# A change to a kernel

A Trainium2 kernel in raw Bass. Each change is traced through the code before it is run; then its result is given, and at the end why.

## The inputs

From the reference program:

~~~python
D_MODEL = 1024
BATCH = 1
SEQ = 256
DEPTH = 2
N_A = DEPTH // 2
N_B = DEPTH - N_A
N_DENSE = (DEPTH + 1) // 2
N_MOE = DEPTH // 2
GLA_HEADS = 4
GLA_DK = D_MODEL // 2 // GLA_HEADS
GLA_DV = D_MODEL // GLA_HEADS
GLA_QK = GLA_HEADS * GLA_DK
GLA_V = GLA_HEADS * GLA_DV
GLA_GATE_RANK = 16
GLA_GATE_NORM = 16.0
GLA_CHUNK = 64
GLA_IN = 2 * GLA_QK + GLA_V + GLA_GATE_RANK + GLA_V
SB_HEADS = 8
SB_HEAD_DIM = D_MODEL // SB_HEADS
SB_BLOCK = 128
FFN_DIM = 2816
N_EXPERTS = 8
TOP_K = 2
EXPERT_DIM = 3584
RMS_EPS = 1e-6
HEAD_DIM = 64
A_HEADS = 16
A_WIDTH = A_HEADS * HEAD_DIM
DILATED_PAIRS = ((128, 1), (512, 4), (2048, 16))
B_HEADS = D_MODEL // (2 * HEAD_DIM)
B_QK_WIDTH = 2 * B_HEADS * HEAD_DIM
B_V_DIM = 2 * HEAD_DIM
B_WIDTH = B_HEADS * B_V_DIM
IN_WIDTHS = (A_WIDTH, A_WIDTH, A_WIDTH, A_WIDTH,
             B_QK_WIDTH, B_QK_WIDTH, B_WIDTH, B_WIDTH,
             D_MODEL, D_MODEL)
IN_TOTAL = sum(IN_WIDTHS)
ROPE_THETA = 500000.0
ROPE_DIM = HEAD_DIM // 4
def setup_inputs(seed=0):
    out = dict(first_inputs(seed))
    for name, value in second_inputs(seed + 1).items():
        if name != "x":
            out[name + "_2"] = value
    return out
def setup_inputs(seed=0):
    import zlib
    import numpy as np
    out = dict(_drawn_inputs(seed))
    spreads = {}
    factors = {'norm_w_2': 3.996, 'lambda_k1_2': 3.127, 'subln_w_2': 8.0}
    for name, (base, spread) in spreads.items():
        noise = np.random.default_rng([zlib.crc32(name.encode()), seed]).standard_normal(out[name].shape)
        drawn = base * np.exp(spread * noise) if base else spread * noise
        out[name] = jnp.asarray(drawn.astype(out[name].dtype))
    for name, factor in factors.items():
        out[name] = (out[name] * factor).astype(out[name].dtype)
    return out
~~~

## The kernel

This version passes the check below. Parts that the changes do not touch are left out, as marked.

~~~python
import math
from contextlib import ExitStack, nullcontext
import concourse.bass as bass
from concourse import mybir
F32 = mybir.dt.float32
F32R = mybir.dt.float32r
I32 = mybir.dt.int32
ALU = mybir.AluOpType
ACT = mybir.ActivationFunctionType
AX = mybir.AxisListType.X
P = 128
D = 1024
S = 256
TT = S // P
KC = D // P
EPS = 1e-6
SUB_EPS = 1e-5
GLA_H, GLA_DK, GLA_DV, GLA_C, GLA_RANK = 4, 128, 256, 64, 16
# ... lines 19 to 23 left out
N_EXPERTS, EXPERT_DIM = 8, 3584
N_PAIRS = N_EXPERTS // 2
FC = 256
FFN_STEPS = FFN_DIM // FC
MOE_STEPS = EXPERT_DIM // FC
CAP = P
FEW = P // 2
RANK_AT = (4, 0, 2, 5, 1, 6, 7, 3)
NARROW = (0, 2, 4, 7)
FEW_BY = {0: 24, 2: 24, 4: 24}
# ... lines 34 to 40 stand in the diff
SLOT = 4 * 512
SPLIT = 3
LINE = 512
# ... lines 44 to 60 stand in the diff
    C_AT[_name] = (_n, _w)
    _n += _w
N_CONST = _n
def room(ctx, nc, name, shape, dt=F32):
    tensor = ctx.enter_context(nc.sbuf_tensor(name, shape, dt))
    rest = -(-(-math.prod(shape[1:]) // 8) * 32) % LINE
# ... lines 67 to 72 stand in the diff
        self.base = 0
    def at(self, n):
        return self.base + n
    def close(self, n):
# ... lines 77 to 79 left out
        self.of = {}
# ... lines 81 to 92 left out
class Stream:
    def __init__(self, nc, ctx, prefix, high, low):
        self.nc, self.ctx, self.prefix, self.high, self.low = nc, ctx, prefix, high, low
        self.rounded = ctx.enter_context(nc.semaphore(prefix + "rounded"))
        self.split = ctx.enter_context(nc.semaphore(prefix + "split"))
# ... lines 98 to 100 left out
        self.landing = {}
        self.landed = {}
        self.last = {}
        self.tiles = []
        self.parts = {}
        self.issued = 0
        self.cursor = {"act": 0, "dve": 0}
        self.taken = 0
        self.slot = 0
        self.first_half = None
        self.unsplit = 0
    def splits(self, number):
        return number - self.unsplit
    def sem(self, slot):
        if slot not in self.landing:
            self.landing[slot] = self.ctx.enter_context(self.nc.semaphore(f"{self.prefix}landed_{slot}"))
            self.landed[slot] = 0
        return self.landing[slot]
    def plan(self, slots, parts_of):
        name, memory = slots[self.slot % len(slots)]
# ... lines 121 to 123 left out
        parts = parts_of(memory)
        self.parts[n] = (parts, self.last[name] + 1 if name in self.last else 0)
# ... lines 126 to 135 left out
    def issue_second(self, sync):
        (dst, src), = self.parts.pop(0)[0]
        sync.dma_start(dst[:, SECOND], src[:, SECOND]).then_inc(self.landing[self.tiles[0][1]], 16)
        self.issued = 1
    def issue(self, sync, splits=None, upto=None):
        splits = self.ahead() if splits is None else splits
        while self.issued < (upto or len(self.tiles)) and self.parts[self.issued][1] <= splits:
            parts, need = self.parts.pop(self.issued)
            if need:
                sync.wait_ge(self.split, self.splits(need))
            for dst, src in parts:
                sync.dma_start(dst, src).then_inc(self.landing[self.tiles[self.issued][1]], 16)
            self.issued += 1
    def round_tile(self, act, place, memory, landed, value, before, first_half=None):
        if first_half is not None:
            act.wait_ge(first_half, 16)
        else:
            act.wait_ge(landed, value)
        if before is not None:
            act.wait_ge(self.used, before)
        self.nc.scalar.activation(self.high[:, place, FIRST], memory[:, FIRST], ACT.Copy).then_inc(self.rounded_first, 1)
        if first_half is not None:
            act.wait_ge(landed, value)
        self.nc.scalar.activation(self.high[:, place, SECOND], memory[:, SECOND], ACT.Copy).then_inc(self.rounded, 1)
    def rest_of_tile(self, dve, place, memory, rounded):
# ... lines 161 to 164 left out
        self.nc.vector.tensor_tensor(self.low[:, place, SECOND], memory[:, SECOND], self.high[:, place, SECOND].bitcast(F32),
                                     ALU.subtract).then_inc(self.split, 1)
    def prepare(self, eng, who, upto):
        while self.cursor[who] < min(upto, self.ahead()):
            n = self.cursor[who]
            memory, name, value = self.tiles[n]
# ... lines 171 to 184 left out
def build(nc, I, out, stop=None, cap=CAP):
    with ExitStack() as ctx:
        K = Core()
        K.nc, K.I, K.ctx, K.cap = nc, I, ctx, cap
        K.block = ctx.enter_context(nc.Block())
        def sb(name, shape, dt=F32):
            return room(ctx, nc, name, shape, dt)
        K.h = sb("h", [P, TT, D])
        K.xT = (sb("xT_high", [P, KC, S], F32R), sb("xT_low", [P, KC, S], F32R))
        K.xn = sb("xn", [P, TT, D])
# ... lines 195 to 202 stand in the diff
        K.mm, K.evac_act, K.evac_dve = (Sem(nc, ctx, n) for n in ("matmul", "evac_act", "evac_dve"))
# ... lines 204 to 218 stand in the diff
            "roped", "roped_b", "qk_turned", "q_out", "k_out", "score", "masked", "exp", "weights", "turned", "pT", "values", "silu",
            "first_out", "lam_dot", "lam_exp", "lam", "chain", "chain_b", "values_out", "squared", "head_var", "head_std", "yb", "sigmoid",
            "product", "merged", "ya"):
            K.sems[n] = Sem(nc, ctx, n)
        K.hy = K.sems
        K.const = lambda name: K.consts[:, C_AT[name][0]:C_AT[name][0] + C_AT[name][1]]
        K.ident = K.const("ident")
        K.gains = K.const("gains")
        K.slots = [(i, K.ring[:, i, :]) for i in range(RING)]
        before_hybrid = ctx.enter_context(ExitStack())
        wide = room(before_hybrid, nc, "ring_wide", [P, RING_WIDE - RING, SLOT], F32)
        K.slots_wide = K.slots + [(RING + i, wide[:, i, :]) for i in range(RING_WIDE - RING)]
        K.put = nc.dram_tensor("expert_rows", (TT * S, D), F32).ap()
        K.s_put = ctx.enter_context(nc.semaphore("rows_put"))
# ... lines 233 to 245 left out
def load_inputs(K):
    with nullcontext(K.block) as block:
        @block.scalar
        def _(act):
            act.dma_start(K.consts[:, 0:P + N_GAINS], K.I["consts"][:, 0:P + N_GAINS]).then_inc(K.s_ident, 16)
        @block.sync
        def _(sync):
# ... lines 253 to 258 left out
            sync.dma_start(K.h[:, :, 512:D], x[:, :, 512:D]).then_inc(K.s_x1, 16)
            K.W.issue(sync, 0)
            sync.dma_start(K.consts[:, P + N_GAINS:], K.I["consts"][:, P + N_GAINS:]).then_inc(K.s_consts, 16)
def load_rows(K, sync):
    sync.dma_start(K.row_of_norm[:], K.I["ffn_norm_1"].partition_broadcast(P)).then_inc(K.s_rows, 16)
# ... lines 264 to 266 left out
    sync.dma_start(K.w_router[:], K.I["moe_w_router"][0].rearrange("(k p) n -> p k n", p=P)).then_inc(K.s_router, 16)
def start_turn(K):
    turn = Turn(K, [(K.gains[:, G_ATTN0:G_ATTN0 + KC], K.xT)], ((4, 5), (6, 7)), lambda n, t: (K.s_x1 if n else (K.s_x00, K.s_x01)[t], 16), (6, 7))
    with ExitStack() as ctx:
        warm = room(ctx, K.nc, "warm", [P, 3 * P], F32)
        s_warm = K.ctx.enter_context(K.nc.semaphore("warm_filled"))
        with nullcontext(K.block) as block:
# ... lines 274 to 294 left out
            def _(dve):
                K.nc.vector.memset(warm[:], 1.0).then_inc(s_warm, 1)
                dve.wait_ge(K.s_ident, 16)
                K.nc.vector.tensor_tensor(K.gains_twice[:], K.gains[:, G_LAST:G_LAST + KC], K.gains[:, G_HY0:G_HY0 + KC], ALU.mult).then_inc(K.s_twice, 1)
# ... lines 299 to 314 left out
def plan_proj(K, name, n, slots, head=False, given=0):
    at = list(range(K.W.taken, K.W.taken + given))
    at += [K.W.plan(slots, tile_parts(K.I[name][2 * j + half])) for j, half in tile_order(n, head)[given:]]
    return at[::2]
def step_order(n):
    order = [("guA", 0), ("guB", 0)]
# ... lines 321 to 325 left out
    I, wide = K.I, K.slots_wide
    K.t_gla = plan_proj(K, "gla_in_tiles", 6, wide, True)
    K.t_gla_out = plan_proj(K, "gla_out_tiles", 2, wide, True)
    K.t_ffn = {u: K.W.plan(wide, tile_parts(I["ffn_tiles"][i])) for i, u in enumerate(step_order(FFN_STEPS))}
    K.t_sb = [K.W.plan(wide, tile_parts(I["sb_in_tiles"][2 * SB_BLOCKS[j][0] + half])) for j, half in tile_order(6, True)]
    K.t_sb_out = plan_proj(K, "sb_out_tiles", 2, wide, True)
    K.t_moe = len(K.W.tiles)
# ... lines 333 to 339 left out
    def __init__(self, K, targets, banks, ready, second=None):
        self.K, self.targets, self.banks, self.ready, self.nt = K, targets, banks, ready, len(targets)
# ... lines 342 to 349 left out
    def part(self, n, j, t, pair=1):
# ... lines 351 to 360 left out
        K = self.K
# ... lines 362 to 371 left out
        K = self.K
        for j, (_, dst) in enumerate(self.targets):
# ... lines 374 to 384 left out
        K = self.K
# ... lines 386 to 397 left out
        K = self.K
# ... lines 399 to 410 left out
        self.K.nc.vector.scalar_tensor_tensor(out=self.K.stat[:, 0, :], in0=self.K.sums[:, 0, :], scalar=EPS * D, in1=self.K.sums[:, 1, :],
                                              op0=ALU.add, op1=ALU.add).then_inc(self.K.norm["var"].sem, 1)
# ... lines 413 to 417 left out
        self.K.nc.vector.reciprocal(self.K.rstd[:], self.K.stat[:, 1, :]).then_inc(self.K.norm["rstd"].sem, 1)
# ... lines 419 to 426 left out
        K = self.K
# ... lines 428 to 435 left out
        K = self.K
# ... lines 437 to 441 left out
        K = self.K
        self.wait(dve, "rowed", 2)
        K.nc.vector.tensor_scalar(K.h[:, 1, 0:512], K.h[:, 1, 0:512], K.rstd[:, 1:2], None, ALU.mult).then_inc(K.norm["scaled"].sem, 1)
        K.nc.vector.scalar_tensor_tensor(out=K.h[:, 1, 512:D], in0=K.h[:, 1, 512:D], scalar=K.rstd[:, 1:2], in1=self.row[:, 512:D],
                                         op0=ALU.mult, op1=ALU.mult).then_inc(K.norm["scaled"].sem, 1)
# ... lines 447 to 455 left out
        K = self.K
# ... lines 457 to 462 left out
        K = self.K
# ... lines 464 to 468 left out
        K, n = self.K, 0
# ... lines 470 to 485 left out
        K = self.K
# ... lines 487 to 489 left out
        K.nc.vector.tensor_tensor(K.rstd[:], K.stat[:, 3, :], K.rstd1[:], ALU.mult).then_inc(K.norm["rstd"].sem, 1)
# ... lines 491 to 503 left out
        K = self.K
# ... lines 505 to 509 left out
    first = [(0, 0), (1, 0), (0, 1), (1, 1)] if head else [(0, 0), (0, 1), (1, 0), (1, 1)]
    return first + [(j, half) for j in range(2, n) for half in range(2)]
def project(K, blocks, lhs, dst=None, head=None, tail=None, lhs_ready=(), target=lambda j: 0, between=None, begun=0):
    nc, W = K.nc, K.W
    n, first = len(blocks), W.taken
# ... lines 515 to 521 left out
    order = tile_order(n, head)
# ... lines 523 to 603 left out
def block_half(nc, bank, lhs, W, place, t, half, pe, number, turned=None, closed=False):
# ... lines 605 to 613 left out
def transposes(nc, K, bank, srcs, width=P):
# ... lines 615 to 617 left out
def gla(K, head):
    nc, W, B = K.nc, K.W, K.bank
    first, first_out = K.t_gla[0], K.t_gla_out[0]
    order = tile_order(6, True)
    assert first == W.taken == 0 and first_out == 12
    W.taken += 16
    with ExitStack() as ctx:
        def sb(name, shape):
            return room(ctx, nc, name, shape, F32)
        def sem(name):
            return K.ctx.enter_context(nc.semaphore(name))
# ... lines 629 to 639 left out
        rows = sb("gla_rstd_rows", [GLA_RANK, S])
# ... lines 641 to 652 left out
        flat = lambda x: x[:].rearrange("p h s -> p (h s)")
        two = lambda x, g: x[:, 2 * g:2 * g + 2, :].rearrange("p h s -> p (h s)")
        pair = lambda b: b[:].rearrange("p (h s) -> p h s", h=2)
# ... lines 656 to 660 left out
        tail = Turn(K, [(K.gains[:, G_FFN0:G_FFN0 + KC], K.xT)], ((4, 5), (6, 7)),
                    lambda n, t: ((K.evac_dve.sem, in_dve + 6 + n + 1) if t else (K.evac_act.sem, in_act + 6 + n + 1)))
# ... lines 663 to 667 left out
        stat = lambda row, g: hs[:, row, 4 * g:4 * g + 4]
# ... lines 669 to 701 left out
                        last = nc.tensor.matmul(B[5][0:GLA_RANK, t * P:(t + 1) * P], K.const("ones")[:, 0:GLA_RANK], diag[:, t, :], start=True, stop=True)
# ... lines 703 to 1042 left out
        ev.close(exp=2, z=1, ln=1, silu=2, values=4, oT_high=4, head_var=2, head_std=2, squared=8, score=2, qk_turned=4, yb=8, out=3,
                 chain=4, chain_b=2, turned=2, pT=2, masked=2, values_out=6, sigmoid=1, merged=4)
    return tail
def ffn(K, head):
    nc, W, B = K.nc, K.W, K.bank
    N, first = FFN_STEPS, W.taken
    W.taken += 3 * N
    number = K.t_ffn
    with ExitStack() as ctx:
# ... lines 1052 to 1058 left out
        tail = Turn(K, [(K.gains[:, G_KV:G_KV + KC], K.xT), (K.gains[:, G_ATTN1:G_ATTN1 + KC], K.xq)], ((4, 5), (6, 7)),
                    lambda n, t: (f["added"], first_added + 2 * n + t + 1))
        with nullcontext(K.block) as block:
# ... lines 1062 to 1154 left out
            def _(dve):
                def low_turned(c):
                    dve.wait_ge(f["high"], f.at("high", c + 1))
                    flat = [x[:, c % 2, :, :].rearrange("p f s -> p (f s)") for x in hT]
# ... lines 1159 to 1197 left out
def stick_breaking(K, head):
    nc, B, W = K.nc, K.bank, K.W
    W3 = 3 * P
    first, first_out = K.t_sb[0], K.t_sb_out[0]
    order, out_order = tile_order(6, True), tile_order(2, True)
    assert first == W.taken and first_out == first + 12
    W.taken += 16
    with ExitStack() as ctx:
        def sb(name, shape):
            return room(ctx, nc, name, shape, F32)
# ... lines 1208 to 1213 left out
        for u, slot in enumerate(turned_rows + K.slots_wide):
# ... lines 1215 to 1223 left out
        tail = Turn(K, [(K.gains[:, G_FFN1:G_FFN1 + KC], K.xT)], ((4, 5), (6, 7)),
                    lambda n, t: ((K.evac_dve.sem, in_dve + 6 + n + 1) if t else (K.evac_act.sem, in_act + 6 + n + 1)))
        VALUES_BANK = (4, 5, 6, 7)
        STAY_BANK = (4, 6, 6, 4)
        flat = lambda x, i: x[:, i % 2, :, :].rearrange("p h w -> p (h w)")
# ... lines 1229 to 1232 left out
        with nullcontext(K.block) as block:
# ... lines 1234 to 1287 left out
                        nc.tensor.matmul(b[:, 0:S], K.const("later"), m[:, 0:S], start=True, stop=True, skip_group_check=True)
                        nc.tensor.matmul(b[:, P:S], K.const("ones"), m[:, S:W3], start=False, stop=True, skip_group_check=True)
                        nc.tensor.matmul(b[:, S:W3], K.const("later"), m[:, S:W3], start=True, stop=True, skip_group_check=True).then_inc(e["stay"], 1)
# ... lines 1291 to 1436 left out
            def _(dve):
# ... lines 1438 to 1468 left out
                def o_low(i):
                    dve.wait_ge(e["oT_high"], e.at("oT_high", i + 1))
                    high, low = (x[:, 2 * i:2 * i + 2, :].rearrange("p h s -> p (h s)") for x in oT)
# ... lines 1472 to 1534 left out
                nc.vector.tensor_tensor(K.wr[1][:], K.w_router[:], K.wr[0][:].bitcast(F32), ALU.subtract).then_inc(K.s_wr_low, 1)
# ... lines 1536 to 1551 left out
def expert_tile(K, expert, kind, c):
    n = 3 * (c % MOE_STEPS) + ("guA", "guB", "dn").index(kind)
    return K.I["moe_tiles"][bass.ds(expert, 1), n].rearrange("e p n -> (e p) n")
class ExpertSems:
    def __init__(self, nc, ctx, prefix, stream, first, value, scattered_before, put=0, splits=None, free=None, hh_at=None, unsplit=None, memory=None):
        (self.sel, self.gath, self.xh, self.xg, self.silu, self.hid, self.tp, self.hh, self.hT, self.ya, self.yv, self.gps,
         self.gst, self.sc, self.add, self.half) = (
            ctx.enter_context(nc.semaphore(prefix + n)) for n in
            ("chosen", "gathered", "x_rounded", "x", "silu", "hidden", "hiddenT_psum", "hiddenT_rounded", "hiddenT", "y_act",
             "y_dve", "gateT_psum", "gateT", "scattered", "added", "y_half"))
        self.stream, self.first = stream, first
        self.value = value
        self.scattered_before = scattered_before
        self.put = put
        self.splits, self.free, self.hh_at, self.unsplit, self.memory = splits, free, hh_at, unsplit, memory
    def multiplied(self, m):
        return m - self.put if self.put else m
class Round:
    def __init__(self, few_by=None, lead=0, kinds=None):
        N = MOE_STEPS
# ... lines 1572 to 1582 left out
        self.at = {step: i for i, step in enumerate(self.seq)}
# ... lines 1584 to 1595 left out
def moe(K, head):
    nc, W, B = K.nc, K.W, K.bank
    E, N, PAIRS = N_EXPERTS, MOE_STEPS, N_PAIRS
    STEPS = 2 * N
    order = step_order(STEPS)
    PER = len(order)
    number = {u: i for i, u in enumerate(order)}
# ... lines 1603 to 1608 left out
    transfers = early + [u for u in range(PAIRS * PER + SPLIT) if u not in early]
    done, slot_of, previous = [0.0], [None] * len(transfers), [None] * len(transfers)
    for u in range(len(transfers)):
        done.append(done[-1] + (FEW_TILE if narrow_at(u) else WIDE_TILE))
# ... lines 1613 to 1620 stand in the diff
            slot = v - PAIRS * PER
        slot_of[u], previous[u] = slot, last_in.get(slot)
        last_in[slot] = u
        assert previous[u] is None or (previous[u] < u and all(transfers.index(w) < v for w in range(previous[u] + 1)))
    slot_at = lambda u: slot_of[u]
    with ExitStack() as ctx:
        def sb(name, shape, dt=F32):
            return room(ctx, nc, "moe_" + name, shape, dt)
# ... lines 1629 to 1638 stand in the diff
        place_of = ahead[:, 0]
        sel = sb("sel", [P, TT, 2 * P])
        selT = sb("selT", [P, S], F32R)
# ... lines 1642 to 1652 stand in the diff
        weighted = sb("sel_weighted", [P, TT, P])
        picked = weighted[:, :, 0:E * E].rearrange("p t (n e) -> p t n e", n=E)
        summed = sb("gate_summed", [P, S])
        rows = K.xn
        xg = K.xT
        sg = sb("silu", [P, 2, FC])
        hid = sb("hidden", [P, 2, FC])
        hT = (sb("hiddenT_high", [P, 2, 2 * P], F32R), sb("hiddenT_low", [P, 2, 2 * P], F32R))
# ... lines 1661 to 1669 stand in the diff
        for v in range(planned, EARLY):
            W.plan([slots[slot_at(early[v])]], tile_parts(expert_tile(K, 0, order[early[v]][0], rounds[0].seq[order[early[v]][1]][1])))
        runs = [None] * len(transfers)
        for v, u in enumerate(transfers):
            if v < EARLY:
                runs[u] = W.tiles[first + v]
                continue
            name, memory = slots[slot_at(u)]
# ... lines 1678 to 1691 stand in the diff
            n, u = over_tile(n, u)
            return n < PAIRS and rounds[n].narrow(order[u][1])
        split_tiles, last_at, made_splits, made_free = 0, {}, {}, {}
        for n in range(PAIRS + 1):
# ... lines 1696 to 1703 left out
        G = ExpertSems(nc, K.ctx, "moe_", W, first, lambda u, n: (W.landing[runs[n * PER + u][1]], runs[n * PER + u][2]), lambda m: False, PUT,
                       splits=lambda n, u: made_splits[over_tile(n, u)], free=lambda n, u: made_free[over_tile(n, u)], hh_at=lambda n, s: wide_steps[n * STEPS + s + 1], unsplit=narrow_tile, memory=lambda n, u: runs[n * PER + u][0])
        is_put = lambda pair: tuple(rounds[pair].place(pair, q) < PUT for q in range(2))
        slot_numbers = K.const("slots")
# ... lines 1708 to 1721 left out
        def few_gathered_act(act):
            act.wait_ge(few_gathered.sem, few_gathered.at(1))
            nc.scalar.activation(x_few.rearrange("p k n -> p (k n)"), B[2][:], ACT.Copy).then_inc(few_ready.sem, 1)
        def make_sel(dve, G, pair, slot_numbers, slot_of, first=False, r=plain):
            for t in range(TT):
                for q in range(1 if first else 2):
                    to, numbers = sel[:, t, q * P:(q + 1) * P], slot_numbers
                    if q and r.few:
                        to = to.rearrange("p (h n) -> p h n", h=2)
                        numbers = slot_numbers[:, 0:FEW].unsqueeze(1).broadcast_to([P, 2, FEW])
                    ins = nc.vector.tensor_scalar(to, numbers, slot_of[:, t, bass.ds(r.place(pair, q), 1)], None, ALU.is_equal)
                if t == 0 and first:
                    ins.then_inc(first_sel.sem, 1)
            ins.then_inc(G.sel, 1)
        GATHERED = (2, 3, 7, 6)
        def gather(pe, G, n, turned, width=2 * P, before=plain):
# ... lines 1738 to 1751 left out
        def gathered_act(act, G, n, narrow=False):
            for g, b in enumerate(GATHERED):
# ... lines 1754 to 1762 left out
                nc.scalar.activation(x_few[:, 2 * g:2 * g + 2, :], bank[:, :, P:P + FEW], ACT.Copy).then_inc(G.xh, 1)
# ... lines 1764 to 1791 left out
        def round_tile(act, G, n, u):
            at = G.first + u
            G.stream.round_tile(act, at % SPLIT, G.memory(n, u), *G.value(u % PER, n + u // PER), G.free(n, u))
# ... lines 1795 to 1799 left out
        def pe_run(pe, G, n, pair, first_step, late, put=(False, False), beside={}, r=plain):
            F = G.stream
# ... lines 1802 to 1869 left out
            def row_and_gate(q):
# ... lines 1871 to 1908 left out
        def act_run(act, G, n, last_tile, late, put=(False, False), beside={}, r=plain):
            def used(kind, s):
                return n * PER + (G.first + number[kind, s] + 1)
            def split(u):
# ... lines 1913 to 1982 left out
        def dve_run(dve, G, n, pair, last_tile, first_step, third_step, late, put=(False, False), rows_in={}, r=plain):
            def split(u):
# ... lines 1985 to 2001 left out
            for s in range(STEPS):
# ... lines 2003 to 2034 left out
                if put[q] and c == r.put_at[q]:
# ... lines 2036 to 2040 left out
                    else:
                        nc.vector.tensor_tensor(row_of[:, m:m + 1], B[7][:, 0:1], K.const("row_at")[:, 2:3], ALU.add).then_inc(G.gst, 1)
# ... lines 2043 to 2050 left out
        def rows_and_gates(dve):
# ... lines 2052 to 2055 left out
            flat = lambda x: x.rearrange("p t e -> p (t e)")
# ... lines 2057 to 2064 left out
        def place_experts(pool):
# ... lines 2066 to 2069 left out
            shape = [P, TT, E, E]
# ... lines 2071 to 2087 left out
        def add_rows(dve, k, t, half):
            dve.wait_ge(K.s_router, 16 + 32 * (k + 1))
            hv = K.h[:, t, half * 512:(half + 1) * 512]
            nc.vector.tensor_tensor(hv, stage[:, t, half * 512:(half + 1) * 512], hv, ALU.add).then_inc(summed_rows.sem, 1)
# ... lines 2092 to 2100 left out
        overflows = {}
        W.taken += PER
        with nullcontext(K.block) as block:
# ... lines 2104 to 2116 left out
            def _(sync):
                def load(pair, u, src):
                    memory, name, _ = runs[pair * PER + u]
                    if previous[pair * PER + u] is None:
                        sync.dma_start(memory, src).then_inc(W.landing[name], 16)
                        return
                    n, v = divmod(previous[pair * PER + u], PER)
                    if narrow_tile(n, v):
                        sync.wait_ge(W.used, first + n * PER + v + 1)
                    else:
                        sync.wait_ge(W.split, made_splits[n, v])
                    sync.dma_start(memory, src).then_inc(W.landing[name], 16)
                W.issue(sync, first + EARLY)
                sync.wait_ge(K.sems["head_var"].sem, experts_numbered)
                for pair in range(PAIRS):
                    placed_expert = [0 if m == 1 else sync.value_load(table[0:1, E + 1 + m:E + 2 + m], min_val=0, max_val=E - 1) for m in range(2 * pair, 2 * pair + 2)]
                    for v in range(pair * PER if pair else EARLY, (pair + 1) * PER):
                        u = transfers[v] - pair * PER
# ... lines 2135 to 2140 stand in the diff
                            if k:
                                sync.wait_ge(summed_rows.sem, summed_rows.at(2 * TT))
                            else:
                                sync.wait_ge(K.s_put, 16 * PUT)
                            for t in range(TT):
                                rows_at = (k * TT + t) * P
                                sync.dma_start(stage[:, t, :], K.put[rows_at:rows_at + P, :]).then_inc(K.s_router, 16)
# ... lines 2148 to 2202 left out
        W.tiles += [None] * (W.taken + 1 - len(W.tiles))
        for u in range(1, SPLIT):
            W.tiles.append(runs[PAIRS * PER + u])
        W.issued = len(W.tiles)
# ... lines 2207 to 2213 stand in the diff
    part = lambda i, n=1: x[tuple([slice(None)] * (len(x.shape) - 1) + [slice(i, i + n)])]
    then(nc.gpsimd.tensor_tensor(part(0, 4), part(0, 4), part(4, 4), ALU.add))
    then(nc.gpsimd.tensor_tensor(part(0, 2), part(0, 2), part(2, 2), ALU.add))
    then(nc.gpsimd.tensor_tensor(out.unsqueeze(len(out.shape)), part(0), part(1), ALU.add))
def overflowing(K, eng, table):
    eng.wait_ge(K.s_table, 1)
    return eng.value_load(table[0:1, 2 * N_PAIRS:2 * N_PAIRS + 1], min_val=0, max_val=3)
def moe_overflow(K, tail, overflows, table, order, number, slots, run0, before, memory_after, make_sel, gather, gathered_act, gathered_dve, scatter, scattered,
                 round_tile, rest_of_tile, pe_run, act_run, dve_run):
# ... lines 2223 to 2230 stand in the diff
            F.landing[name], F.landed[name] = K.W.landing[name], K.W.landed[name]
        per_slot[name] = per_slot.get(name, 0) + 16
        landed.append(F.landed[name] + per_slot[name])
# ... lines 2234 to 2241 stand in the diff
                more = eng.value_load(table[0:1, bass.ds(pair, 1)], min_val=0, max_val=1)
                n = eng.value_load(table[0:1, bass.ds(pair + PAIRS, 1)], min_val=0, max_val=3)
                with eng.If(more > 0):
                    body(pair, n)
            after()
    with nullcontext(K.block) as block:
        @block.sync
        def _(sync):
            def body(pair, n):
                sync.wait_ge(K.W.split, K.W.splits(K.W.taken + 2))
                for memory, name, value in K.W.tiles[K.W.taken + 1:]:
                    sync.wait_ge(K.W.landing[name], value)
                placed_expert = [sync.value_load(table[0:1, bass.ds(pair * 2 + (N_EXPERTS + 1 + q), 1)], min_val=0, max_val=N_EXPERTS - 1) for q in range(2)]
# ... lines 2255 to 2261 stand in the diff
                for u in range(SPLIT):
                    sync.dma_start(memory_after[u], next_tile(K, u)).then_inc(again_landed, 16)
                sync.wait_ge(again_low, SPLIT)
            each(sync, overflows["SP"], body, after)
        @block.tensor
        def _(pe):
# ... lines 2268 to 2272 left out
            def after():
# ... lines 2274 to 2279 left out
                for t in range(TT):
                    for k in range(4):
                        matmul3(nc, K.bank[t][:], tuple(x[:, k, t * P:(t + 1) * P] for x in K.xT),
                                F.operand(K.W.taken % SPLIT, slice(k * 512, (k + 1) * 512)), start=(k == 0), stop=(k == 3), skip_group_check=True)
            each(pe, overflows["PE"], body, after)
        @block.scalar
        def _(act):
# ... lines 2287 to 2293 stand in the diff
                act.sem_inc(left, 1)
            def after():
                act.wait_ge(again_landed, 16 * SPLIT)
                for u in range(SPLIT):
                    nc.scalar.activation(F.high[:, (K.W.taken + u) % SPLIT, :], memory_after[u], ACT.Copy).then_inc(again_high, 1)
# ... lines 2299 to 2306 left out
        def _(dve):
# ... lines 2308 to 2316 left out
            def after():
                for u in range(SPLIT):
                    dve.wait_ge(again_high, u + 1)
                    nc.vector.tensor_tensor(F.low[:, (K.W.taken + u) % SPLIT, :], memory_after[u], F.high[:, (K.W.taken + u) % SPLIT, :].bitcast(F32), ALU.subtract).then_inc(again_low, 1)
# ... lines 2321 to 2325 left out
                                                              op0=ALU.mult, op1=ALU.subtract)
                    last.then_inc(again_low, 1)
            each(dve, overflows["DVE"], body, after)
# ... lines 2329 to 2343 stand in the diff
        K.s_xn = s_xn
        counted, tabled, numbered = K.sems["roped_b"], K.sems["chain_b"], K.sems["head_var"]
# ... lines 2346 to 2351 stand in the diff
                def work(n):
                    for _ in range(n):
                        nc.tensor.matmul(B[2][:, 0:2 * P], K.const("ones"), K.const("slots"), start=True, stop=True)
# ... lines 2355 to 2372 left out
                pe.wait_ge(r["chosen"], r.at("chosen", 1))
# ... lines 2374 to 2381 left out
            def _(act):
# ... lines 2383 to 2386 left out
                act.wait_ge(K.s_rowed, 4)
                for t in range(TT):
                    nc.scalar.activation(K.xn[:, t, :], K.xn[:, t, :], ACT.Copy, scale=K.rstd[:, t:t + 1]).then_inc(s_xn, 1)
                K.W.prepare(act, "act", K.W.taken + 2)
                act.wait_ge(r["matmuls"], r.at("matmuls", 3))
                nc.scalar.activation(ct[:, 0, :], B[4][:, 0:E], ACT.Copy).then_inc(counted.sem, 1)
                act.wait_ge(r["shifted"], r.at("shifted", 1))
                nc.scalar.activation(ex[:], ex[:], ACT.Exp).then_inc(r["exp"], 1)
            @block.vector
            def _(dve):
# ... lines 2397 to 2404 left out
                for t in range(TT):
                    cols = slice(512, D)
                    nc.vector.tensor_tensor(K.xn[:, t, cols], K.h[:, t, cols], K.row_of_norm[:, cols], ALU.mult).then_inc(K.s_rowed, 1)
# ... lines 2408 to 2424 left out
                nc.vector.tensor_scalar(ch[:], rank[:], 1.5, None, ALU.is_lt).then_inc(r["chosen"], 1)
                dve.wait_ge(r["matmuls"], r.at("matmuls", 3))
                dve.wait_ge(r["chosen"], r.at("chosen", 1))
# ... lines 2428 to 2431 left out
                nc.vector.tensor_tensor(ex[:], lg[:], st[:, 0, :].unsqueeze(2).broadcast_to([P, TT, E]), ALU.subtract).then_inc(r["shifted"], 1)
                dve.wait_ge(r["exp"], r.at("exp", 1))
# ... lines 2434 to 2438 left out
            def _(pool):
# ... lines 2440 to 2446 left out
                counts, key, place, ids = (ct[:, i, :] for i in (0, 1, 5, 6))
# ... lines 2448 to 2458 left out
                nc.gpsimd.tensor_copy(table[:, E + 1:2 * E + 1], ids[0:1, :]).then_inc(numbered.sem, 1)
# ... lines 2460 to 2535 left out
def hybrid(K, layer, head):
# ... lines 2537 to 2558 left out
    with ExitStack() as ctx:
        attention = ctx.enter_context(ExitStack())
        def sb(name, shape, dt=F32, ctx=attention):
            return room(ctx, nc, f"hy{layer}_{name}", shape, dt)
# ... lines 2563 to 2628 left out
        with nullcontext(K.block) as block:
# ... lines 2630 to 2633 left out
            def _(pe):
                def two_scores(h):
# ... lines 2636 to 2641 left out
                    for t, cols in PARTS:
                        for m in range(2):
                            rows = slice(64 * m, 64 * m + 64)
# ... lines 2645 to 2652 left out
                def values(h):
# ... lines 2654 to 2659 left out
                    for s_block in range(TT):
                        for m in range(2):
                            v = sec(VA)[:, s_block, (h + m) * 64:(h + m + 1) * 64]
                            rows, at = slice(64 * m, 64 * m + 64), S * (h // 2 % 2)
# ... lines 2664 to 2695 left out
            def _(act):
                def exp(h):
# ... lines 2698 to 2796 left out
        flat = lambda b: b[:].rearrange("p (k n) -> p k n", k=4)
# ... lines 2798 to 2813 left out
        with nullcontext(K.block) as block:
# ... lines 2815 to 2857 left out
            def _(act):
                def exp(h):
# ... lines 2860 to 2962 left out
        number = {u: v for v, u in enumerate(tiles)}
# ... lines 2964 to 2967 left out
        with nullcontext(K.block) as block:
# ... lines 2969 to 3017 left out
            def _(act):
                def high(dst, j, bank, n, **scale):
# ... lines 3020 to 3049 left out
            def _(dve):
# ... lines 3051 to 3054 left out
                def low(dst, j, bank, n):
                    wait(dve, "q_out", n)
                    nc.vector.tensor_tensor(cols(dst[1], j), flat(B[bank]), cols(dst[0], j).bitcast(F32), ALU.subtract).then_inc(E["k_out"].sem, 1)
                def product(name, block_, t):
                    if t == 0:
                        dve.wait_ge(K.mm.sem, K.mm.at(ends.index((name, block_)) + 1))
                    else:
                        dve.wait_ge(W.used, first + number[name, block_, 1] + 1)
# ... lines 3063 to 3068 left out
                nc.vector.tensor_scalar(lam[:, 5:6], K.gains[:, G_SUB + layer:G_SUB + layer + 1], 1.0 - lam_init, None, ALU.mult).then_inc(E["lam"].sem, 1)
# ... lines 3070 to 3127 left out
def step_tiles(w_gate, w_up, w_down, n):
    import numpy as np
    out = []
    for kind, c in step_order(n):
        if kind == "dn":
            t = np.asarray(w_down)[c * FC:(c + 1) * FC].reshape(2, P, D).transpose(1, 0, 2)
        else:
            rows, cols = slice(*((0, 512) if kind == "guA" else (512, 1024))), slice(c * FC, (c + 1) * FC)
# ... lines 3136 to 3138 left out
def weight_tiles(inputs):
# ... lines 3140 to 3160 left out
    arrays["gla_w_lr"] = np.ascontiguousarray(np.asarray(I["gla_w_in"][0])[:, c0:c0 + GLA_RANK].reshape(KC, P, GLA_RANK).transpose(1, 0, 2))
    return arrays
def constants(gains):
    import numpy as np
# ... lines 3165 to 3171 stand in the diff
    tab["sbmask"] = np.concatenate([t < s, np.ones((P, P)), t < s], 1)
    dist = np.concatenate([t - s, t + P - s, t - s], 1)
    tab["causal"] = np.where(dist >= 0, 0.0, NEG)
    count = sum(((dist >= 0) & (dist <= w) & (dist % d == 0)).astype(int) for w, d in ((128, 1), (512, 4), (2048, 16)))
# ... lines 3176 to 3188 left out
    consts = np.ascontiguousarray(np.concatenate([f(tab[n]) for n, _ in _CONST], 1))
    reset = f(np.arange(GLA_H * S) % GLA_C != 0).reshape(1, -1)
    return consts, reset
def kernel(**inputs):
# ... lines 3193 to 3201 left out
    gains = np.ascontiguousarray(np.concatenate([chunks(a) for a in (
# ... lines 3203 to 3213 left out
~~~

## The check

Each version is built for the chip and then run in the instruction-level simulator with its race detector on. The run must end, and the outputs must be finite and agree with the reference within bounds. A version can fail by a data race, a semaphore race, a deadlock, NaN or inf, wrong values, a read of memory that it has not written, or a refusal by the build. The simulator fills memory that was never written with NaN and refuses most reads of bytes that still belong to an earlier tile. The race detector takes semaphore waits and drains, with what follows from them, as order. Queue order serves between TensorE's matmuls and transposes, except in the row-tile case below; on another engine it does not order a compute instruction's write after an earlier compute instruction's read, whatever the distance. It also counts as data races, when nothing orders them, two engines on one PSUM bank and 32-partition quadrant, reads included; two matmuls from different row tiles of one tiling mode into one bank and quadrant; and two Pool instructions in which different Q7 cores both read or both write the same 16 partitions, the cores being counted from each operand's start partition. A wait on an engine's compute instruction covers its earlier compute instructions. Most reads of SBUF or PSUM bytes last written under another tensor's name are refused, padding included.

## Change 1, to the kernel above

~~~diff
--- before.py
+++ after.py
@@ -34,7 +34,7 @@
 LAST_ROUND = (0, 0, 1) * 7 + (1,) * 7
 LEAD = 2
 NORM_AT = 24
-EARLY = 14
+EARLY = 16
 A_H, A_HD = 16, 64
 B_H, B_HD = 8, 64
 NEG = -1e30
@@ -44,17 +44,17 @@
 FIRST, SECOND = slice(0, SLOT // 2), slice(SLOT // 2, SLOT)
 RING, RING_WIDE = 2, 4
 WIDE_TILE, FEW_TILE = 2.7, 1.9
-EXTRA = 7
-CYCLE = (RING_WIDE + 5, RING_WIDE + 6, 0, 1, 2, 3, 4, 5, 6, 7, 8)
-MOE_RING = len(CYCLE)
-ONCE = RING_WIDE + EXTRA
+EXTRA = 8
+IN_STAGE, IN_ROWS = RING_WIDE + EXTRA, RING_WIDE + EXTRA + 1
+CYCLE = (RING_WIDE + 5, RING_WIDE + 6, 0, 1, 2, 3, 4, 5, 6, 7, 8, RING_WIDE + 7)
+FILL = CYCLE + (IN_STAGE, IN_ROWS)
 G_ATTN0, G_FFN0, G_KV, G_ATTN1, G_FFN1, G_HY0, G_HY1 = (KC * i for i in range(7))
 G_BGATE = 7 * KC
 G_HEAD = G_BGATE + GLA_H
 G_SUB = G_HEAD + 2
 G_LAST = G_SUB + 2
 N_GAINS = G_LAST + KC
-_CONST = [("ident", P), ("gains", N_GAINS), ("glamask", P), ("later", P), ("ones", P), ("sbmask", 384), ("upto", P), ("slots", 2 * P),
+_CONST = [("ident", P), ("gains", N_GAINS), ("in_line", -(P + N_GAINS) % P), ("glamask", P), ("later", P), ("sbmask", 384), ("upto", P), ("ones", P), ("slots", 2 * P),
           ("causal", 384), ("dilneg", 384), ("cos", 16), ("sin", 16), ("before", 64), ("count_on", 16), ("row_at", 5), ("rank_at", 8), ("rank_key", 8), ("expert", 8), ("limit", 8)]
 C_AT, _n = {}, 0
 for _name, _w in _CONST:
@@ -67,6 +67,14 @@
     if rest:
         ctx.enter_context(nc.sbuf_tensor(name + "_rest", [P, rest // 4], F32))
     return tensor
+def parts(tensor, *shapes):
+    out, at = [], 0
+    for shape in shapes:
+        n = math.prod(shape)
+        flat = tensor[:, at:at + n]
+        out.append(flat if len(shape) == 1 else flat.rearrange("p (a b) -> p a b", a=shape[0]) if len(shape) == 2 else flat.rearrange("p (a b c) -> p a b c", a=shape[0], b=shape[1]))
+        at += n
+    return out
 class Sem:
     def __init__(self, nc, ctx, name):
         self.sem = ctx.enter_context(nc.semaphore(name))
@@ -195,8 +203,8 @@
         K.ring = sb("ring", [P, RING, SLOT])
         high, low = sb("w_high", [P, SPLIT, SLOT], F32R), sb("w_low", [P, SPLIT, SLOT], F32R)
         K.consts = sb("consts_sb", [P, N_CONST])
-        K.stat, K.sums, K.sums2 = sb("stat", [P, 4, TT]), sb("sums", [P, 2, TT]), sb("sums_again", [P, 2, TT])
-        K.rstd, K.rstd1 = sb("rstd", [P, TT]), sb("rstd_first", [P, TT])
+        K.stat, K.sums, K.sums2, K.rstd, K.rstd1, K.gains_twice, K.w_router = parts(
+            sb("small", [P, 20 + KC + KC * N_EXPERTS]), (4, TT), (2, TT), (2, TT), (TT,), (TT,), (KC,), (KC, N_EXPERTS))
         K.bank = [ctx.enter_context(nc.psum_tensor(f"bank{i}", [P, 512], F32)) for i in range(8)]
         K.W = Stream(nc, ctx, "w_", high, low)
         K.s_x00, K.s_x01, K.s_half, K.s_x1, K.s_ident, K.s_consts, K.s_out = (ctx.enter_context(nc.semaphore(n)) for n in ("x_loaded_00", "x_loaded_01", "first_half_landed", "x_loaded_1", "ident_loaded", "consts_loaded", "out_stored"))
@@ -204,15 +212,15 @@
         K.norm = {n: Sem(nc, ctx, n) for n in ("sumsq", "var", "std", "rstd", "xT_psum", "xT_high", "xT_low", "rowed", "sumsq2", "chain_norm", "std2",
                                                "h_scaled", "scaled_first", "scaled")}
         K.norm["chain"] = K.norm["chain_norm"]
-        K.wr = tuple(sb("route_w_" + n, [P, KC, N_EXPERTS], F32R) for n in ("high", "low"))
+        wr = sb("route_w", [P, 2, KC, N_EXPERTS], F32R)
+        K.wr = (wr[:, 0], wr[:, 1])
         K.s_wr_high, K.s_wr_low = (ctx.enter_context(nc.semaphore("route_w_" + n)) for n in ("rounded", "rest"))
-        K.gains_twice = sb("gains_twice", [P, KC])
         K.s_twice = ctx.enter_context(nc.semaphore("gains_twice"))
-        K.w_router = sb("w_router", [P, KC, N_EXPERTS])
         K.s_router = ctx.enter_context(nc.semaphore("moe_router_loaded"))
         K.s_rows = ctx.enter_context(nc.semaphore("rows_loaded"))
         K.s_rowed = ctx.enter_context(nc.semaphore("rows_times_norm"))
-        K.row_of_norm, K.row_last = sb("row_of_norm", [P, D]), sb("row_last", [P, D])
+        K.rows = sb("rows_of_norms", [P, 2, D])
+        K.row_of_norm, K.row_last = K.rows[:, 0, :], K.rows[:, 1, :]
         K.lam_in = sb("lam_in", [P, 2, 4, B_HD])
         K.sems = {}
         for n in (
@@ -1613,8 +1621,8 @@
     free_at = lambda u: done[u + 1] if narrow_at(u) else done[max(0, u - SPLIT + 1)] + WIDE_TILE
     last_in = {}
     for v, u in enumerate(transfers):
-        if v <= MOE_RING:
-            slot = (CYCLE + (ONCE,))[v]
+        if v < len(FILL):
+            slot = FILL[v]
         elif v < PAIRS * PER:
             slot = min((slot for slot in CYCLE if v < LAST or slot >= SPLIT), key=lambda slot: free_at(last_in[slot]))
         else:
@@ -1629,10 +1637,11 @@
         extra = sb("ring", [P, EXTRA, SLOT])
         slots = K.slots_wide + [(RING_WIDE + i, extra[:, i, :]) for i in range(EXTRA)]
         first = K.t_moe
-        posm = sb("slot_of", [P, TT, E + 2])
-        gate = sb("gate", [P, TT, E + 2])
-        table = sb("table", [1, 2 * E + 1], I32)
-        by_place = sb("by_place", [P, 5 * TT * E])
+        posm, gate, by_place, slot_gates, chosen, count, row_gate = parts(
+            sb("small", [P, 2 * TT * (E + 2) + 5 * TT * E + 2 + TT * E + 2 * TT * E + 2 * TT * E]),
+            (TT, E + 2), (TT, E + 2), (5 * TT * E,), (2,), (TT, E), (2, TT, E), (TT, E, 2))
+        numbers = sb("numbers", [P, 3 * E + 1], I32)
+        table, row_of = numbers[0:1, 0:2 * E + 1], numbers[:, 2 * E + 1:]
         ahead = sb("ahead", [P, TT, E, E])
         placed = {n: by_place[:, i * TT * E:(i + 1) * TT * E].rearrange("p (t e) -> p t e", t=TT) for i, n in enumerate(("slot_of", "gate", "slot_over"))}
         placed_rows = by_place[:, 3 * TT * E:].rearrange("p (t e c) -> p t e c", t=TT, e=E)
@@ -1642,11 +1651,6 @@
         with ExitStack() as same_place:
             logitsT = room(same_place, nc, "route_logitsT", [E, S], F32)
         selT_few = sb("selT_few", [P, S])
-        slot_gates = sb("slot_gates", [P, 2])
-        chosen = sb("chosen", [P, TT, E])
-        count = sb("count", [P, 2, TT, E])
-        row_gate = sb("row_and_gate", [P, TT, E, 2])
-        row_of = sb("row_of_slot", [P, E], I32)
         PUT = E - 2
         summed_rows = K.sems["score"]
         rows_summed = summed_rows.at(4 * TT)
@@ -1661,9 +1665,10 @@
         with ExitStack() as same_place:
             stage = room(same_place, nc, "moe_stage", [P, TT, D])
         y = (sb("y_high", [P, D], F32R), sb("y_low", [P, D], F32R))
-        slots.append((ONCE, stage[:].rearrange("p t d -> p (t d)")))
-        x_few = K.row_last[:, 0:KC * FEW].rearrange("p (k n) -> p k n", k=KC)
-        hT_few = K.row_last[:, KC * FEW:KC * FEW + 2 * P].rearrange("p (s n) -> p s n", s=2)
+        slots += [(IN_STAGE, stage[:].rearrange("p t d -> p (t d)")), (IN_ROWS, K.rows[:].rearrange("p i d -> p (i d)"))]
+        dead = C_AT["glamask"][0]
+        assert C_AT["upto"][0] + P - dead == KC * FEW + 2 * P
+        x_few, hT_few = parts(K.consts[:, dead:dead + KC * FEW + 2 * P], (KC, FEW), (2, P))
         planned = len(W.tiles) - first
         assert all(W.tiles[first + u][1] == slot_at(u) for u in range(planned))
         assert early[:planned] == list(range(planned)) and all(previous[u] is None or previous[u] < planned for u in early)
@@ -1678,14 +1683,16 @@
             W.sem(name)
             W.landed[name] += 16
             runs[u] = (memory, name, W.landed[name])
-        run0 = runs[:PER]
+        plain_slots = CYCLE[:9]
+        run0 = [slots[plain_slots[u % 9]] for u in range(PER)]
+        plain_before = [u - 9 if u >= 9 else None for u in range(PER)]
         with nullcontext(K.block) as block:
             @block.sync
             def _(sync):
                 sync.wait_ge(W.used, K.t_sb_out[0] + 3)
-                W.issue(sync, W.cursor["dve"], first + MOE_RING - 2)
+                W.issue(sync, W.cursor["dve"], first + FILL.index(7))
                 sync.wait_ge(W.used, K.t_sb_out[0] + 4)
-                W.issue(sync, W.cursor["dve"])
+                W.issue(sync, W.cursor["dve"], first + FILL.index(IN_ROWS))
         plain = Round()
         over_tile = lambda n, u: (n + u // PER, u % PER)
         def narrow_tile(n, u):
@@ -2135,6 +2142,7 @@
                         load(pair, u, expert_tile(K, placed_expert[rounds[pair].place(pair, rounds[pair].seq[order[u][1]][0]) - 2 * pair], order[u][0], rounds[pair].seq[order[u][1]][1]))
                         if v == NORM_AT:
                             sync.wait_ge(K.s_xn, TT)
+                            sync.wait_ge(W.split, made_splits[divmod(slot_of.index(IN_ROWS), PER)])
                             sync.dma_start(K.row_of_norm[:], K.I["final_norm"].partition_broadcast(P)).then_inc(K.s_rows, 16)
                         if pair == PAIRS - 1 and u in [number["guA", ROWS_AT[k]] for k in range(2)]:
                             k = [number["guA", ROWS_AT[k]] for k in range(2)].index(u)
@@ -2207,7 +2215,7 @@
         W.cursor["act"] = W.cursor["dve"] = W.taken + 2
         for u in range(SPLIT):
             W.last[runs[PAIRS * PER + u][1]] = W.taken + u
-        moe_overflow(K, tail, overflows, table, order, number, slots, run0, previous[:PER], [memory for memory, _, _ in runs[PAIRS * PER:]], lambda dve, G, pair: make_sel(dve, G, pair, slot_numbers[:, P:2 * P], placed["slot_over"]),
+        moe_overflow(K, tail, overflows, table, order, number, slots, run0, plain_before, [memory for memory, _, _ in runs[PAIRS * PER:]], lambda dve, G, pair: make_sel(dve, G, pair, slot_numbers[:, P:2 * P], placed["slot_over"]),
                      gather, gathered_act, gathered_dve, scatter, scattered, round_tile, rest_of_tile, pe_run, act_run, dve_run)
     return tail
 def total(nc, then, out, x):
@@ -2223,8 +2231,7 @@
     nc, PAIRS, PER = K.nc, N_PAIRS, len(order)
     F = Stream(nc, K.ctx, "over_", K.W.high, K.W.low)
     landed, per_slot = [], {}
-    for i, (kind, c) in enumerate(order):
-        name = run0[i][1]
+    for name, _ in run0:
         if name < RING_WIDE:
             F.sem(name)
         else:
@@ -2234,8 +2241,8 @@
     finished = K.ctx.enter_context(nc.semaphore("over_finished"))
     left = K.ctx.enter_context(nc.semaphore("over_left"))
     again_landed, again_high, again_low = (K.ctx.enter_context(nc.semaphore("over_again_" + n)) for n in ("landed", "rounded", "split"))
-    G = ExpertSems(nc, K.ctx, "over_", F, 0, lambda u, n: (F.landing[run0[u][1]], n * per_slot[run0[u][1]] + landed[u]), lambda m: m % 2,
-                   splits=lambda n, u: n * PER + (u + 1), free=lambda n, u: n * PER + (u - SPLIT + 1), hh_at=lambda n, s: n * 2 * MOE_STEPS + s + 1, unsplit=lambda n, u: False, memory=lambda n, u: run0[u][0])
+    G = ExpertSems(nc, K.ctx, "over_", F, 0, lambda u, n: (F.landing[run0[u][0]], n * per_slot[run0[u][0]] + landed[u]), lambda m: m % 2,
+                   splits=lambda n, u: n * PER + (u + 1), free=lambda n, u: n * PER + (u - SPLIT + 1), hh_at=lambda n, s: n * 2 * MOE_STEPS + s + 1, unsplit=lambda n, u: False, memory=lambda n, u: run0[u][1])
     def each(eng, some, body, after):
         with eng.If(some > 0):
             with eng.Fori(0, PAIRS) as pair:
@@ -2255,7 +2262,7 @@
                 for u, (kind, c) in enumerate(order):
                     if before[u] is not None:
                         sync.wait_ge(F.split, n * PER + (before[u] + 1))
-                    sync.dma_start(run0[u][0], expert_tile(K, placed_expert[c // MOE_STEPS], kind, c)).then_inc(F.landing[run0[u][1]], 16)
+                    sync.dma_start(run0[u][1], expert_tile(K, placed_expert[c // MOE_STEPS], kind, c)).then_inc(F.landing[run0[u][0]], 16)
                 sync.wait_ge(finished, n + 1)
                 sync.sem_inc(left, 1)
             def after():
@@ -2287,7 +2294,7 @@
             def body(pair, n):
                 act.wait_ge(K.W.used, K.W.taken + 1)
                 for u in range(SPLIT):
-                    F.round_tile(act, u, run0[u][0], *G.value(u, n), None)
+                    F.round_tile(act, u, run0[u][1], *G.value(u, n), None)
                 gathered_act(act, G, n)
                 act_run(act, G, n, PER, None)
                 act.wait_ge(finished, n + 1)
@@ -2329,15 +2336,9 @@
 def route(K, posm, gate, ch, table, ahead, place_of, lgT, head, choose):
     nc, B, E = K.nc, K.bank, N_EXPERTS
     with ExitStack() as ctx:
-        def sb(name, shape):
-            return room(ctx, nc, "route_" + name, shape, F32)
-        lg = sb("logits", [P, TT, E])
+        lg, tie, rank, ex, st, ct = parts(room(ctx, nc, "route_small", [P, 3 * TT * E + TT * E * E + 3 * TT + 7 * E], F32),
+                                          (TT, E), (TT, E, E), (TT, E), (TT, E), (3, TT), (7, E))
         s_lgT = K.ctx.enter_context(nc.semaphore("route_logitsT"))
-        tie = sb("tie", [P, TT, E, E])
-        rank = sb("rank", [P, TT, E])
-        ex = sb("exp", [P, TT, E])
-        st = sb("stat", [P, 3, TT])
-        ct = sb("counts", [P, 7, E])
         s_xn, v, K.s_table = (K.ctx.enter_context(nc.semaphore("route_" + n)) for n in
                                          ("rows", "chain", "table"))
         r = Sems(K, dict(matmuls="values", chosen="weights", shifted="silu", exp="exp"))
@@ -2346,6 +2347,7 @@
         with nullcontext(K.block) as block:
             @block.sync
             def _(sync):
+                sync.wait_ge(K.s_rowed, 4)
                 K.W.issue(sync, K.W.cursor["dve"])
             @block.tensor
             def _(pe):
@@ -3165,7 +3167,7 @@
     i = np.arange(P)
     f = lambda x: np.asarray(x, np.float32)
     t, s = i[:, None], i[None, :]
-    tab = {"ident": t == s, "gains": gains, "glamask": (t <= s) & (t // GLA_C == s // GLA_C), "later": t > s, "ones": np.ones((P, P)),
+    tab = {"ident": t == s, "gains": gains, "in_line": np.zeros((P, C_AT["in_line"][1])), "glamask": (t <= s) & (t // GLA_C == s // GLA_C), "later": t > s, "ones": np.ones((P, P)),
            "upto": t <= s, "slots": np.broadcast_to(np.arange(1, 2 * P + 1), (P, 2 * P))}
     if CAP < P:
         tab["slots"] = np.broadcast_to(np.concatenate([np.where(i < CAP, i + 1, -1), i + 1 + CAP]), (P, 2 * P))
~~~

### Trace

1. The hunks, in order.
 - EARLY goes from 14 to 16.
 - EXTRA goes from 7 to 8. CYCLE has 12 slots, FILL = CYCLE plus IN_STAGE (12) and IN_ROWS (13). MOE_RING and ONCE go.
 - `_CONST` gains `in_line`, and `ones` moves behind `upto`.
 - `parts` is new and cuts one flat tensor into views.
 - K's small tensors, `wr` and the two norm rows become views of shared tensors.
 - Slot choice uses FILL. The moe and route small tensors are merged.
 - `x_few` and `hT_few` move from `row_last` into constants. `K.rows` becomes ring slot 13.
 - The overflow run gets its own nine slots, as (name, memory) pairs.
 - Issue limits change. New waits: `K.s_rowed` in route, and `W.split` before the final norm load.
 - `constants` gets a zero block for `in_line`.

2. Constants. N_GAINS = 64 + 8 = 72, and -(128 + 72) % 128 = 56, so `glamask` starts at column 256. The second load, `K.consts[:, P + N_GAINS:]`, covers `in_line`, and the host array supplies 56 zero columns, so widths agree. glamask 128 + later 128 + sbmask 384 + upto 128 = 768 = 8*64 + 256: the assert holds.

3. Do later users still need those four constants? The warm-up matmuls in route use `ones` and `slots`, both outside the range. `later` and `sbmask` belong to stick-breaking; `causal` and `dilneg` lie after. If route's unseen matmuls read `upto`, the writes of `x_few` and, later on the same engine, `hT_few` follow `act.wait_ge(few_gathered.sem, ...)`, a wait on a later PE instruction, which covers PE's earlier reads. The tensor name stays `consts_sb`. No printed reader comes later.

4. `parts` sizes. K: 8+4+4+2+2 = 20, plus 8 and 64. Moe: 20+20+80+2+16+32+32 = 202, as the formula gives. Route: lg, rank, ex 48, tie 128, st 6, ct 56 = 238. `numbers` has 25 columns: table 0..16 on partition 0, `row_of` 17..24. Each view keeps its old shape and dtype, and its start is a multiple of 4 bytes, which the Trainium skill's SBUF page requires of fp32 operands. Variables named `parts` in `Stream` are locals. This closes.

5. Space. Extra grows by 8192 bytes. With 512-byte lines, K: seven small tensors 3584 to 512 saves 3072, `wr` saves 512, consts goes from 9076 (9216) to 9300 (9728) and costs 512: net 3072. Moe: nine lines 4608 to 1024 + 512 saves 3072. Route: six lines 3072 to 1024 saves 2048. The sum is 8192, so the combined moe and route peak is unchanged; hybrid's base shrinks. A peak in moe alone would grow by 2048, but route allocates on top of moe, taking more. Fits if it fitted before.

6. Early transfers. FILL = 9,10,0,...,8,11,12,13. `FILL.index(7)` = 9, the old MOE_RING - 2, so the first issue stops at the same tile. The second, after `t_sb_out[0] + 4`, issues tiles 9 to 12 into slots 7, 8, 11 and the stage. Slot 11 is new memory at the end of `extra`; all four output tiles have been used by then, so PE's reads of attention tensors are done. Slots 9 and 10 keep their address, since `extra` still starts the moe allocations.

7. Tiles 14 and 15 choose by `free_at`: slot 9 (tile 0, 2.7) and then slot 10 (tile 1). Their previous tiles are below `planned` given the first six FILL entries, unchanged from before. Issue waits on their splits. Closed.

8. Slot 13 over the norm rows. Would the tile overwrite `row_of_norm` while it is being read? Route's sync now does `sync.wait_ge(K.s_rowed, 4)` before issuing tile 13, and act waits on the same four products before scaling, so these are all the products. The loads of `row_last` are not printed; the old code overwrote it with `x_few` in the first round, so it held nothing needed after that. Whether a reader falls between route and that point is unseen; nothing printed reads it.

9. The reverse: `row_of_norm` is reloaded at v == 24, after `W.split >= made_splits[...]`. `slot_of` is indexed by u, so `.index(IN_ROWS)` gives the tile, and `divmod` gives the (pair, tile) key that `load` also uses. The split follows rounding, so both readers of memory are covered. Could the tile be narrow, read by PE directly? Early tiles take `expert_tile(K, 0, ...)`, place 1, which is not in NARROW = (0, 2, 4, 7). Closed.

10. Can that wait hang the sync queue? It blocks loads from v = 25 on, so tile u = early[13] must be splittable from loaded tiles. Place-1 tiles are interleaved with narrow ones; the round's sequence is left out. With LEAD 2 and 14 narrow steps spread evenly over steps 2 to 23, wide steps are 0, 1, 2, 4, 7, 10. Taking gu at 3s-1, 3s and dn at 3s+4, early is 0-7, 10, 11, 12, 16, 20, 21, 25, 29; early[13] = 21. The unfilled tiles below are 8, 9, 13, 14, 15, 17, 18, 19, at v = 16 to 23, all loaded before the wait. A sparser spacing (wide at 5, 8) would give 24 with tiles 21, 22 at v = 25, 26. The printed lines show no hang.

11. Stage: slot 12's tile precedes `y`, which shares its place, and the row loads wait for `K.s_put`, far behind that tile's split. Closed.

12. Overflow. `run0` is (name, memory) and every printed user is switched: `run0[u][0]` for semaphores, `[1]` for memory. Nine slots give `before` = u - 9; tile 9's load waits split n*84 + 1. `slots[i]` has name i. Per-slot totals come from the same list, so `n * per_slot + landed[u]` is consistent. Names 4 and up start at `K.W.landed`. Closed.

13. Weighing. No certain fault emerges. The riskiest new access is the tile in the norm rows: `wait_ge(K.s_rowed, 4)` closes it in front, `made_splits[...]` behind. The residue is a hang at v = 24 or an unseen use of `row_last` or of a removed name. A pass is forecast.

Verdict before the run: it passes the check (chance of passing: 72 in 100).

### Result

The version passed the check.

## Why change 1 passed

A near version failed with a data race:

~~~text
RaceCondition: Single-core race (core 0)
READ(rows_of_norms) without proper synchronization with prior op WRITE(rows_of_norms) that updates rows_loaded to 160, but this READ only waited on rows_loaded >= 144. The prior op is SDMA packets on HWDGE queue of SP (qSPDynamicHW) engines 0,1,2,3,4,5,6,7,8,9,10,11,12,13,14,15 (#112 on engine 0).
Prior Instruction I-4173 :  SP DMACopy wait:S[route_rows]>=2 out=[dt.float32@rows_of_norms_set:[[2048, 128], [1, 1024]]] in=[dt.float32@in_final_norm_set:[[0, 128], [1, 1024]]] queue=qSPDynamicHW mode=Copy oob_is_err=True cce_op=AluOpType.bypass single_packet=False ant_dge_precooked=True  update:S[rows_loaded]+=16
[cut]
~~~

From that version to this one:

~~~diff
--- before.py
+++ after.py
@@ -2143,4 +2143,5 @@
                         if v == NORM_AT:
                             sync.wait_ge(K.s_xn, TT)
+                            sync.wait_ge(W.split, made_splits[divmod(slot_of.index(IN_ROWS), PER)])
                             sync.dma_start(K.row_of_norm[:], K.I["final_norm"].partition_broadcast(P)).then_inc(K.s_rows, 16)
                         if pair == PAIRS - 1 and u in [number["guA", ROWS_AT[k]] for k in range(2)]:
~~~

The easiest place to break is ring slot 13. `(IN_ROWS, K.rows[:].rearrange("p i d -> p (i d)"))` makes a weight-tile slot out of both norm rows. The final norm is later loaded into `K.row_of_norm`, the first half of that slot.

In front, `sync.wait_ge(K.s_rowed, 4)` holds the tile until the norm products are done. Behind, `sync.wait_ge(W.split, made_splits[divmod(slot_of.index(IN_ROWS), PER)])` holds the norm load until that tile's rounded and remainder parts exist. `slot_of` goes by tile, and IN_ROWS is outside CYCLE, so the index names the slot's only tile, a wide one.

The near version lacked only this second wait. Its load waited on `S[route_rows]>=2`, that is `K.s_xn`, which says nothing about the ring tile. The message reports a READ of `rows_of_norms` that waited on `rows_loaded >= 144`, not ordered after the write that raises it to 160. The reader's name is cut; likely it is the rounding or the remainder of the tile in slot 13.

The message supplies the rule: a compute engine's read and an SP load's write of the same bytes need a wait that orders them. It words the lack from the side of the read, but here the read has to come first. The added wait orders the load after that tile's readers. On a chip the load could overwrite weights before use; not run.

The trace in hindsight. The forecast was right. Step 9 decided it: it names the `W.split` wait and checks that the index finds the right tile and that the tile is not narrow. Step 8 closes the other direction.

One clause is false as worded. Step 6 says that slots 9 and 10 keep their address, but step 5 counts 3072 bytes off the tensors of K that are allocated before them. What stays is their offset from the start of the moe allocations. The verdict did not turn on this.

Step 10 guessed the left-out round sequence; the pass settles its doubt about a hang in the checked run. Steps 3, 7, 8 and 11 lean partly on left-out lines: route's matmuls, the count `planned`, the later readers of `row_last`, and when `y` is first written. Step 5 assumed that the peak lies where route allocates. The build and the simulator accepted all of these.

To carry over. When a buffer that receives a late load is also made a ring slot, check that the load waits for the last reader of the ring tile, and that the index in that wait names that tile; a wait for the buffer's old readers does not cover it.
